# A change to a kernel

A Trainium2 kernel in Tile. Each change is traced through the code before it is run; then its result is given, and at the end why.

## The inputs

From the reference program:

~~~python
D_MODEL = 1024
BATCH = 1
SEQ = 256
DEPTH = 2
N_A_LAYERS = DEPTH // 2
N_B_LAYERS = DEPTH - N_A_LAYERS
MLSTM_HEADS = 4
MLSTM_INNER = 2 * D_MODEL
MLSTM_HEAD_DIM = MLSTM_INNER // MLSTM_HEADS
CONV_WIDTH = 4
MLSTM_CHUNK = 128
ATTN_HEADS = 16
ATTN_HEAD_DIM = D_MODEL // ATTN_HEADS
MOBA_BLOCK = 256
MOBA_TOPK = 3
MOBA_QCHUNK = 32
N_EXPERTS = 16
N_GROUPS = 4
EXPERTS_PER_GROUP = N_EXPERTS // N_GROUPS
MOE_TOPK = 2
D_FF_EXPERT = 512
MOE_ROW_BLOCK = 256
DEEPNORM_ALPHA = (2.0 * DEPTH) ** 0.25
DEEPNORM_BETA = (8.0 * DEPTH) ** -0.25
LN_EPS = 1e-5
N_MOD_PER_LAYER = 6
kernel_name = 'hybrid_mlstm_moba_groupmoe'
~~~

The reference program's inputs, by name, type and shape:

~~~text
x: float32 [1, 256, 1024]
c: float32 [1, 1024]
w_ada: float32 [1024, 14336]
b_ada: float32 [14336]
ln_g: float32 [2, 2, 1024]
ln_b: float32 [2, 2, 1024]
a_w_in: float32 [1, 1024, 4096]
a_conv_w: float32 [1, 4, 2048]
a_conv_b: float32 [1, 2048]
a_wq: float32 [1, 4, 512, 512]
a_wk: float32 [1, 4, 512, 512]
a_wv: float32 [1, 4, 512, 512]
a_w_if: float32 [1, 2048, 8]
a_b_if: float32 [1, 8]
a_gn_g: float32 [1, 2048]
a_skip: float32 [1, 2048]
a_w_out: float32 [1, 2048, 1024]
b_w_kv: float32 [1024, 2048]
b_wq: float32 [1, 1024, 1024]
b_wo: float32 [1, 1024, 1024]
moe_w_router: float32 [1024, 16]
moe_b_router: float32 [16]
moe_w_gate: float32 [2, 16, 1024, 512]
moe_w_up: float32 [2, 16, 1024, 512]
moe_w_down: float32 [2, 16, 512, 1024]
~~~

## The kernel

This version passes the check below. Parts that the changes do not touch are left out, as marked.

~~~python
from collections import deque
from contextlib import ExitStack
import numpy as np
import concourse.bass as bass
import concourse.tile as tile
from concourse import mybir
F32 = mybir.dt.float32
F32R = mybir.dt.float32r
BF16 = mybir.dt.bfloat16
I32 = mybir.dt.int32
AF = mybir.ActivationFunctionType
OP = mybir.AluOpType
AX = mybir.AxisListType
PSUM = bass.MemoryType.PSUM
P = 128
D = 1024
S = 256
NT = S // P
KD = D // P
DI = 2048
KI = DI // P
NH = 4
DH = DI // NH
AH = 16
E = 16
NG = 4
F = 512
SLOTS = 64
ALPHA = (2.0 * 2) ** 0.25
EPS = 1e-5
RING = 10
RING2 = 9
RATE = (1.0, 1.2, 1.2)
ON_PE = ()
AHEAD = 100
POOL_LO = 2
QZ = 3
AT = 3
BACC = dict(dynamic_dma_scratch_size=1024)
BIG = 1e30
def _columns(groups):
    at, span, o = {}, [], 0
    for g, names in enumerate(groups):
        o0 = o
        for n, w in names:
            at[n] = (g, o - o0, w)
            o += w
        span.append((o0, o - o0))
    return at, span, o
PC, PC_SPAN, NPC = _columns(((("c", KD), ("bada", 112), ("lng", 32), ("lnb", 32), ("wr", KD * E), ("br", E)),
                             (("cb", KI), ("gn", KI), ("skip", KI), ("cw", 4 * KI), ("wif", KI * 8), ("bif", 2))))
CS, CS_SPAN, NCS = _columns(((("ident", P), ("iota", SLOTS), ("idx", E), ("sel4", 32), ("selr", E)),
# ... lines 53 to 57 left out
    def put(name, v):
        g, o, w = CS[name]
        o += CS_SPAN[g][0]
        a[:, o:o + w] = v
# ... lines 62 to 82 left out
def body(tc, **aps):
    with ExitStack() as ctx:
        _body(ctx, tc, **aps)
def _body(ctx, tc, x, w_ada, a_w_in, a_wq, a_wk, a_wv, a_w_out, b_w_kv, b_wq, b_wo, moe_w_gate, moe_w_up,
          moe_w_down, pc, rows, cst, out):
    nc = tc.nc
    V, A, G, T = nc.vector, nc.scalar, nc.gpsimd, nc.tensor
    keep = ctx.enter_context(tc.tile_pool(name="keep", bufs=1))
    small = ctx.enter_context(tc.tile_pool(name="small", bufs=2))
    ring = ctx.enter_context(tc.tile_pool(name="ring", bufs=RING))
    psA = ctx.enter_context(tc.tile_pool(name="psA", bufs=4, space=PSUM))
    psB = ctx.enter_context(tc.tile_pool(name="psB", bufs=4, space=PSUM))
    def bankA(name):
        return psA.tile([P, 512], F32, tag="A", name=name)
    def bankB(name):
        return psB.tile([P, 512], F32, tag="B", name=name)
    cs = {0: keep.tile([P, CS_SPAN[0][1]], F32, name="cs")}
    pk = {0: keep.tile([P, PC_SPAN[0][1]], F32, name="pk")}
    xt = keep.tile([P, NT, D], F32, name="xt")
    rw = keep.tile([P, P], F32, name="rw")
# ... lines 103 to 109 left out
    def C(name):
        g, o, w = CS[name]
        return cs[g][:, o:o + w]
    def K(name):
        g, o, w = PC[name]
        return pk[g][:, o:o + w]
    def load_group(pool, tiles, spans, src, g):
        o, w = spans[g]
        tiles[g] = pool.tile([P, w], F32, name=f"group{len(tiles)}_{w}")
        A.dma_start(tiles[g], src[:, o:o + w])
    ident = C("ident")
    more = []
    work = []
    count = [0]
    def piece(name, src):
        count[0] += 1
        q = RING2 / (RING + RING2)
        pool = more[0] if more and int(count[0] * q) != int((count[0] - 1) * q) else ring
        t = pool.tile([P, 2048], F32, tag="w", name=name)
        v = t.rearrange("p (a b) -> p a b", b=src.shape[1])
        nc.sync.dma_start(v, src.rearrange("(k p) n -> p k n", p=P))
        return v
    def cols(w, j, name):
        v = [piece(f"{name}_{i}", w[512 * i:512 * i + 512, 512 * j:512 * j + 512]) for i in range(2)]
        return lambda k: v[k // 4][:, k % 4, :]
    turn = [0]
    def split(pool, src, name, n=512):
        hi = pool.tile([P, n], F32R, tag="whi", name=f"{name}h")
        lo = pool.tile([P, n], F32R, tag="wlo", name=f"{name}l")
        turn[0] += 1
        A.copy(hi, src)
        (G if turn[0] % POOL_LO == 0 else V).tensor_tensor(lo, src, hi.bitcast(F32), op=OP.subtract)
        return hi, lo
    def split_at(tile_, src):
        A.copy(tile_[:, 0, :], src)
        V.tensor_tensor(tile_[:, 1, :], src, tile_[:, 0, :].bitcast(F32), op=OP.subtract)
        return tile_[:, 0, :], tile_[:, 1, :]
    def split_to(hi, lo, src):
        A.copy(hi, src)
        V.tensor_tensor(lo, src, hi.bitcast(F32), op=OP.subtract)
    def mm3(ps, l, r, start, stop):
        T.matmul(ps, l[0], r[0], start=start, stop=False, skip_group_check=True)
        T.matmul(ps, l[0], r[1], start=False, stop=False, skip_group_check=True)
        T.matmul(ps, l[1], r[0], start=False, stop=stop, skip_group_check=True)
    def dense_cm(pool, w, ks, act, banks, name, part=None):
        for i, k in enumerate(ks):
            if part is not None and i not in part:
                continue
            pump()
            with tc.high_priority(AHEAD):
                hi, lo = split(pool, w(k), f"{name}{k}")
            h, l = act(i)
            for c in range(4):
                o = banks[c // 2][:, 256 * (c % 2):256 * (c % 2) + 256]
                mm3(o, (hi[:, P * c:P * c + P], lo[:, P * c:P * c + P]), (h, l), i == 0 and c % 2 == 0, i == len(ks) - 1)
    def dense_tm(pool, w, ks, act, banks, name):
        for i, k in enumerate(ks):
            pump()
            with tc.high_priority(AHEAD):
                wp = split(pool, w(k), f"{name}{k}")
            for t in range(NT):
                mm3(banks[t], act(i, t), wp, i == 0, i == len(ks) - 1)
    mod = keep.tile([P, 14, KD], F32, name="mod")
    coef = keep.tile([P, 8, KD], F32, name="coef")
    csil = keep.tile([P, KD], F32, name="csil")
    epsc = keep.tile([P, 1], F32, name="epsc")
    ones = keep.tile([P, 32], F32, name="ones")
# ... lines 177 to 180 left out
    before = keep.tile([P, P], BF16, name="before")
    onesq = keep.tile([P, P], BF16, name="onesq")
    G.memset(onesq, 1.0)
    def is_gate(j):
        return j < 12 and j % 3 == 2
    def ada_columns(j, hf, mr):
        pt = bankB(f"adat{j}_{hf}")
        q = slice(64 * hf, 64 * hf + 64)
        for b in range(2):
            T.transpose(pt[:, 64 * b:64 * b + 64], mr[q, P * b:P * b + P], ident[q, q])
        k = 4 * hf
        V.tensor_tensor(mod[:, j, k:k + 4].rearrange("p (g b) -> p b g", b=2),
                        pt[:, 0:P].rearrange("p (b g z) -> p b g z", b=2, g=2)[:, :, :, 0],
                        K("bada")[:, 8 * j + k:8 * j + k + 4].rearrange("p (g b) -> p b g", b=2), op=OP.add)
    def ada_load(j, hf, i):
        return piece(f"ada{j}_{hf}_{i}", w_ada[512 * i:512 * i + 512, D * j + 512 * hf:D * j + 512 * hf + 512])
    def ada_sum(j, hf, red, accs):
        ps = bankB(f"adaps{j}_{hf}")
        for z in range(2):
            o = ps[64 * hf + 32 * z:64 * hf + 32 * z + 32, 0:256]
            for q, a in enumerate(accs):
                T.matmul(o, red, a[:, 256 * z:256 * z + 256], start=(q == 0), stop=(q == len(accs) - 1 and not is_gate(j)))
            if is_gate(j):
                for y in range(2):
                    r = 64 + 8 * (j // 3) + 4 * hf + 2 * z + y
                    T.matmul(o[:, P * y:P * y + P], ident[:, r:r + 32], rw, start=False, stop=(y == 1))
        if not is_gate(j):
            mr = small.tile([P, 256], F32, tag="cv", name=f"mr{j}_{hf}")
        elif hf == 0:
            mr = gaterow[j] = keep.tile([P, 256], F32, tag=f"mr{j % 2}", name=f"mr{j}")
        else:
            mr = gaterow[j]
        q = slice(64 * hf, 64 * hf + 64)
        A.copy(mr[q, :], ps[q, 0:256])
        return mr
    def ada_columns(j, hf, mr):
        pt = bankB(f"adat{j}_{hf}")
        q = slice(64 * hf, 64 * hf + 64)
        for b in range(2):
            T.transpose(pt[:, 64 * b:64 * b + 64], mr[q, P * b:P * b + P], ident[q, q])
        k = 4 * hf
        V.tensor_tensor(mod[:, j, k:k + 4].rearrange("p (g b) -> p b g", b=2),
                        pt[:, 0:P].rearrange("p (b g z) -> p b g z", b=2, g=2)[:, :, :, 0],
                        K("bada")[:, 8 * j + k:8 * j + k + 4].rearrange("p (g b) -> p b g", b=2), op=OP.add)
    def ada_end(j, hf, red, accs, delay):
        mr = ada_sum(j, hf, red, accs)
        for _ in range(delay):
            yield 0
        if not is_gate(j):
            ada_columns(j, hf, mr)
    def ada_steps(j, hf, nacc=1, delay=8):
        acc = [work[0].tile([P, 512], F32, tag="adacc", name=f"adacc{j}_{hf}_{i}") for i in range(nacc)]
# ... lines 233 to 243 left out
        for _ in range(delay):
            yield 0
        yield from ada_end(j, hf, ones, acc, delay // 4)
    def ada_pe(j, hf, delay=2):
# ... lines 248 to 253 left out
        pr = work[0].tile([P, 512], F32, tag="adacc", name=f"adapr{j}_{hf}")
        A.copy(pr, ps)
        yield 8
        for _ in range(delay):
            yield 0
        yield from ada_end(j, hf, C("sel4"), [pr], delay)
    def run_all(g):
        for _ in g:
            pass
# ... lines 263 to 265 left out
    def step(g):
        try:
            return next(g)
        except StopIteration:
            return None
    def pump():
        for g in list(tail):
            if step(g) is None:
                tail.remove(g)
        rate[1] = min(rate[1] + rate[0], 4.0)
        while todo and rate[1] >= 1:
            r = step(todo[0])
            if r:
                rate[1] -= r
            else:
                tail.append(todo.popleft())
    def ada_all():
        for q in (tail, todo):
            while q:
                run_all(q.popleft())
    def queue(js, r):
        rate[0] = r
        todo.extend((ada_pe if j in ON_PE else ada_steps)(j, hf) for j in js for hf in range(2))
    def gate_rows(j):
        gt = keep.tile([P, D], F32, tag="gate", name=f"gate{j}")
        for h in range(2):
            pg = bankB(f"adag{j}_{h}")
            for g in range(2):
                q = 2 * h + g
                T.matmul(pg[:, 256 * g:256 * g + 256], ident[:, 32 * q:32 * q + 1].to_broadcast([P, P]), gaterow[j],
                         start=True, stop=True)
            A.activation(gt[:, 512 * h:512 * h + 512], pg, AF.Identity, bias=ones[:, 0:1])
        return gt
    def coefs(i, ln, jsh, ks=slice(0, KD)):
        sc = coef[:, 2 * i, :]
        sh = coef[:, 2 * i + 1, :]
        V.tensor_scalar(sc[:, ks], mod[:, jsh + 1, ks], 1.0, None, op0=OP.add)
        if ln is None:
            V.tensor_copy(sh[:, ks], mod[:, jsh, ks])
        else:
            V.tensor_tensor(sh, sc, K("lnb")[:, 8 * ln:8 * ln + 8], op=OP.mult)
            V.tensor_tensor(sh, sh, mod[:, jsh, :], op=OP.add)
            V.tensor_tensor(sc, sc, K("lng")[:, 8 * ln:8 * ln + 8], op=OP.mult)
        return sc, sh
    def ln_rows(ln, pool, tag, scale):
        t = pool.tile([P, 2, D], F32, tag=tag, name=f"lnrow{ln}")
        for q in range(2):
            for h in range(2):
                A.activation(t[:, q, 512 * h:512 * h + 512], ln_bank(ln, q, h, bankB), AF.Copy, scale=scale)
        return t
    def ln_bank(ln, q, h, bank):
        pg = bank(f"lnps{ln}_{q}_{h}")
        for z in range(4):
            r = 32 * q + 8 * ln + 4 * h + z
            T.matmul(pg[:, P * z:P * z + P], ident[:, r:r + 1].to_broadcast([P, P]), rw, start=True, stop=True)
        return pg
    def modulated(src, emit, name, k2s=range(KD // 2)):
        for k2 in k2s:
            pt = bankB(f"{name}{k2}")
            for kk in range(2):
                k = 2 * k2 + kk
                for t in range(NT):
                    T.transpose(pt[:, 256 * kk + P * t:256 * kk + P * t + P], src[:, t, P * k:P * k + P], ident)
            for kk in range(2):
                emit(2 * k2 + kk, pt[:, 256 * kk:256 * kk + 256], k2 % 2)
    def affine(dst, ps, sc, sh, k, odd):
        if odd:
            V.tensor_scalar(dst, ps, sc[:, k:k + 1], sh[:, k:k + 1], op0=OP.mult, op1=OP.add)
        else:
            A.activation(dst, ps, AF.Identity, bias=sh[:, k:k + 1], scale=sc[:, k:k + 1])
    def affine_split(hi, lo, sc, sh, nm):
        def emit(k, ps, odd):
            t = small.tile([P, S], F32, tag="cv", name=f"{nm}{k}")
            affine(t, ps, sc, sh, k, odd)
            split_to(hi[:, k, :], lo[:, k, :], t)
        return emit
    def rstd_of(dst, var):
        A.activation(dst, var, AF.Sqrt, bias=epsc)
        V.reciprocal(dst, dst)
    def add_gated(t, h, y, gate, name):
        c = slice(512 * h, 512 * h + 512)
        tmp = small.tile([P, 512], F32, tag="lntmp", name=f"lntmp{name}{t}{h}")
        V.tensor_tensor(tmp, y, gate[:, c], op=OP.mult)
        V.tensor_tensor(xt[:, t, c], xt[:, t, c], tmp, op=OP.add)
    def ln_stats(t, y, gate, name):
        st = small.tile([P, 2, 6], F32, tag="lnst", name=f"lnst{name}{t}")
        mv = small.tile([P, 2], F32, tag="lnmv", name=f"lnmv{name}{t}")
        rs = small.tile([P, 1], F32, tag="lnrs", name=f"lnrs{name}{t}")
        for h in range(2):
            if y is not None:
                add_gated(t, h, y[h], gate, name)
            V.bn_stats(st[:, h, :], xt[:, t, 512 * h:512 * h + 512])
        V.bn_aggr(mv, st)
        rstd_of(rs, mv[:, 1:2])
        return mv[:, 0:1], rs
    def normalise(t, st, on_act=False):
        if on_act:
            nb = small.tile([P, 1], F32, tag="lnnb", name=f"lnnb{count[0]}_{t}")
            V.scalar_tensor_tensor(nb, st[0], -1.0, st[1], op0=OP.mult, op1=OP.mult)
            A.activation(xt[:, t, :], xt[:, t, :], AF.Identity, bias=nb, scale=st[1])
            return
        V.tensor_scalar(xt[:, t, :], xt[:, t, :], st[0], st[1], op0=OP.subtract, op1=OP.mult)
    def ln_affine(row):
        for t in range(NT):
            G.tensor_tensor(xt[:, t, :], xt[:, t, :], row[:, 0, :], op=OP.mult)
            G.tensor_tensor(xt[:, t, :], xt[:, t, :], row[:, 1, :], op=OP.add)
    actx = ExitStack()
    pa = actx.enter_context(tc.tile_pool(name="pa", bufs=1))
    work.append(actx.enter_context(tc.tile_pool(name="worka", bufs=2)))
    ph = pa.tile([P, KD, S], F32R, name="hh")
    pl_ = pa.tile([P, KD, S], F32R, name="hl")
    xc = pa.tile([P, KI, S], F32, name="xc")
    vall = pa.tile([P, NH, NT, DH], F32, tag="vall", name="vall")
    sT = pa.tile([P, NH, 384], F32, name="sT")
    load_group(pa, pk, PC_SPAN, pc, 1)
    wif = pa.tile([P, KI, 32], F32, name="wif")
    G.memset(wif, 0.0)
    G.tensor_copy(wif[:, :, 0:8], K("wif").rearrange("p (k j) -> p k j", j=8))
    wsp = actx.enter_context(tc.tile_pool(name="wsp", bufs=5))
    cw = K("cw").rearrange("p (j k) -> p j k", j=4)
    win = {}
    banks = [[(bankA, bankB)[h // 2](f"xm{h}_{i}") for i in range(2)] for h in range(3)]
    hact = lambda k: (ph[:, k, :], pl_[:, k, :])
    def xm_dense(h, w, banks, part):
        dense_cm(wsp, w, range(KD), hact, banks, f"win{h}_", part)
    sc, sh = coef[:, 0, :], mod[:, 0, :]
    def start_ada(q):
        ps = bankB(f"adas{q}")
        for m in (1, 0):
            w = piece(f"ada{m}_{q}", w_ada[:, D * m + 256 * q:D * m + 256 * q + 256])
            acc = work[0].tile([P, 2, 256], F32, tag="adacc", name=f"adacc{m}_{q}")
            for k in range(KD):
                a, c = acc[:, k % 2, :], csil[:, k:k + 1]
                if k < 2:
                    V.tensor_scalar(a, w[:, k, :], c, None, op0=OP.mult)
                else:
                    V.scalar_tensor_tensor(a, w[:, k, :], c, a, op0=OP.mult, op1=OP.add)
            for i in range(2):
                T.matmul(ps[32 * m:32 * m + 32, 0:256], ones, acc[:, i, :], start=(i == 0), stop=(i == 1))
        mr = small.tile([P, 256], F32, tag="cv", name=f"mrs{q}")
        A.copy(mr[0:64, :], ps[0:64, 0:256])
        pt = bankB(f"adat{q}")
        for b in range(2):
# ... lines 409 to 413 left out
        modulated(xt, affine_split(ph, pl_, sc, sh, "aff0_"), f"tx{q}", range(q, q + 1))
    def start_loads(q):
        v = piece(f"win01_{q}", a_w_in[256 * q:256 * q + 256, 0:1024])
        for k in range(2):
            for h in range(2):
                win[h, 2 * q + k] = v[:, k, 512 * h:512 * h + 512]
        if q % 2 == 0:
            v = piece(f"win2_{q}", a_w_in[256 * q:256 * q + 512, 1024:1536])
            for k in range(4):
                win[2, 2 * q + k] = v[:, k, :]
        if q == 1:
            A.dma_start(cs[0][:, P:], cst[:, P:CS_SPAN[0][1]])
            load_group(pa, cs, CS_SPAN, cst, 1)
            A.dma_start(rw[0:96, :], rows)
            G.tensor_copy(before, C("before"))
    def start_dense(q, hs=range(3)):
        for h in hs:
            xm_dense(h, lambda k: win[h, k], banks[h], range(2 * q, 2 * q + 2))
    start_ada(0)
    start_loads(0)
# ... lines 434 to 439 left out
    def xm_part(h, banks=None):
        if banks is None:
            banks = [bankA(f"xm{h}_{i}") for i in range(2)]
            xm_dense(h, cols(a_w_in, h, f"win{h}"), banks, None)
        xm = pa.tile([P, 4, 3 + S], F32, tag="xm", name=f"xm{h}")
        G.memset(xm[:, :, 0:3], 0.0)
        for i in range(2):
            A.copy(xm[:, 2 * i:2 * i + 2, 3:3 + S], banks[i].rearrange("p (a b) -> p a b", a=2))
        mh = pa.tile([P, 4, S], F32R, tag="mh", name=f"mh{h}")
        ml = pa.tile([P, 4, S], F32R, tag="ml", name=f"ml{h}")
        split_to(mh, ml, xm[:, :, 3:3 + S])
        cv = pa.tile([P, 4, S], F32, tag="q", name=f"cv{h}")
        for j in range(4):
            for c in range(4):
                n = 4 * h + c
                if j == 0:
                    V.tensor_scalar(cv[:, c, :], xm[:, c, 0:S], cw[:, 0, n:n + 1], K("cb")[:, n:n + 1], op0=OP.mult, op1=OP.add)
                else:
                    V.scalar_tensor_tensor(cv[:, c, :], xm[:, c, j:j + S], cw[:, j, n:n + 1], cv[:, c, :], op0=OP.mult, op1=OP.add)
        A.activation(xc[:, 4 * h:4 * h + 4, :], cv, AF.Silu)
        ch = pa.tile([P, 4, S], F32R, tag="ch", name=f"ch{h}")
        cl = pa.tile([P, 4, S], F32R, tag="cl", name=f"cl{h}")
        split_to(ch, cl, xc[:, 4 * h:4 * h + 4, :])
        return mh, ml, ch, cl
    def qkv_part(h, parts):
        mh, ml, ch, cl = parts
        wv, wq, wk = [(lambda v: lambda k: v[:, k, :])(piece(f"w{n}{h}", w[h])) for n, w in (("v", a_wv), ("q", a_wq), ("k", a_wk))]
        banks = [bankA(f"v{h}_{t}") for t in range(NT)]
        dense_tm(wsp, wv, range(4), lambda k, t: (mh[:, k, P * t:P * t + P], ml[:, k, P * t:P * t + P]), banks, f"wv{h}_")
        for t in range(NT):
            A.copy(vall[:, h, t, :], banks[t])
        qT = pa.tile([P, 4, S], F32, tag="q", name=f"qT{h}")
        kT = pa.tile([P, 4, S], F32, tag="k", name=f"kT{h}")
        for nm, w, dst in (("q", wq, qT), ("k", wk, kT)):
            banks = [bankA(f"{nm}{h}_{i}") for i in range(2)]
            dense_cm(wsp, w, range(4), lambda k: (ch[:, k, :], cl[:, k, :]), banks, f"w{nm}{h}_")
            for i in range(2):
                pv = banks[i].rearrange("p (a b) -> p a b", a=2)
                A.copy(dst[:, 2 * i:2 * i + 2, :], pv)
        ps = bankB(f"sps{h}")
        for k in range(4):
            T.matmul(ps[:, 0:S], kT[:, k, 0:P], qT[:, k, :], start=(k == 0), stop=(k == 3))
        for k in range(4):
            T.matmul(ps[:, S:384], kT[:, k, P:S], qT[:, k, P:S], start=(k == 0), stop=(k == 3))
        A.activation(sT[:, h, :], ps[:, 0:384], AF.Copy, scale=DH ** -0.5)
    def gates_part():
# ... lines 486 to 489 left out
        sif = pa.tile([P, S], F32, name="sif")
        V.tensor_copy(sif, pif[:, 0:S])
        pg2 = bankB("pgates")
        T.matmul(pg2[0:NH, 0:S], C("self")[:, 0:4], sif, start=True, stop=True)
        T.matmul(pg2[0:NH, S:2 * S], C("self")[:, 4:8], sif, start=True, stop=True)
        r1 = [small.tile([NH, 2, S], F32, tag="lntmp", name=f"grow{i}") for i in range(2)]
        gi, gf, ge, gu = [r1[i // 2][:, i % 2, :] for i in range(4)]
        gl, gd = [small.tile([NH, S], F32, tag="cv", name=f"growa{i}") for i in range(2)]
        gb, gz = [work[0].tile([NH, 384], F32, tag="arg", name=f"growb{i}")[:, 0:S] for i in range(2)]
        gg, gm = ge, gu
        V.tensor_scalar(gi, pg2[0:NH, 0:S], K("bif")[0:NH, 0:1], None, op0=OP.add)
        V.tensor_scalar(gf, pg2[0:NH, S:2 * S], K("bif")[0:NH, 1:2], None, op0=OP.add)
        V.scalar_tensor_tensor(ge, gf, -1.0, gf, op0=OP.mult, op1=OP.min)
        A.activation(ge, ge, AF.Exp)
        V.tensor_scalar(gu, ge, 1.0, None, op0=OP.add)
        A.activation(gl, gu, AF.Ln)
        V.tensor_scalar(gd, gu, -1.0, None, op0=OP.add)
        V.tensor_tensor(gd, ge, gd, op=OP.subtract)
        V.reciprocal(gu, gu)
        V.tensor_tensor(gd, gd, gu, op=OP.mult)
        V.tensor_tensor(gl, gl, gd, op=OP.add)
        V.scalar_tensor_tensor(gf, gf, 0.0, gl, op0=OP.min, op1=OP.subtract)
        G.memset(gz, 0.0)
        V.tensor_tensor_scan(gb, gf, gz, 0.0, op0=OP.add, op1=OP.add)
        V.tensor_tensor(gg, gi, gb, op=OP.subtract)
        gM = pa.tile([P, S], F32, name="gM")
        G.memset(gM, 0.0)
        V.tensor_tensor_scan(gM[0:NH, :], gg, gz, 0.0, op0=OP.max, op1=OP.max)
        V.tensor_tensor(gm, gb, gM[0:NH, :], op=OP.add)
        A.activation(gm, gm, AF.Exp, scale=-1.0)
        pcol = bankB("pgcol")
        for t in range(NT):
            T.transpose(pcol[:, 8 * t:8 * t + 4], gg[:, P * t:P * t + P], ident[0:NH, 0:NH])
            T.transpose(pcol[:, 8 * t + 4:8 * t + 8], gm[:, P * t:P * t + P], ident[0:NH, 0:NH])
        gcol = pa.tile([P, NT, 8], F32, name="gcol")
        V.tensor_copy(gcol, pcol[:, 0:16].rearrange("p (t j) -> p t j", t=2))
        return gM, gcol
    def decay_part(h, gM, gcol):
        hide = C("hide")
        pm = bankB(f"pm{h}")
        T.matmul(pm[:, 0:S], ident[:, h:h + 1].to_broadcast([P, P]), gM, start=True, stop=True)
        arg = work[0].tile([P, 384], F32, tag="arg", name=f"arg{h}")
        V.scalar_tensor_tensor(arg[:, 0:S], pm[:, 0:S], gcol[:, 0, h:h + 1], hide, op0=OP.subtract, op1=OP.max)
        V.scalar_tensor_tensor(arg[:, S:384], pm[:, P:S], gcol[:, 1, h:h + 1], hide[:, 0:P], op0=OP.subtract, op1=OP.max)
        A.activation(arg, arg, AF.Exp, scale=-1.0)
        V.tensor_tensor(sT[:, h, :], sT[:, h, :], arg, op=OP.mult)
    start_dense(3, range(1))
    parts = xm_part(0, banks[0])
    start_dense(3, range(1, 3))
    queue((2, 3, 4, 5, 12, 13, 6, 7), RATE[0])
    for h in range(1, NH):
        nxt = xm_part(h, banks[h] if h < 3 else None)
        qkv_part(h - 1, parts)
        parts = nxt
    gM, gcol = gates_part()
    qkv_part(NH - 1, parts)
    zs = {}
    def z_dense(h, part):
        if h not in zs:
            zs[h] = cols(a_w_in, 4 + h, f"wz{h}"), [(bankA if h < 2 else bankB)(f"z{h}_{i}") for i in range(2)]
        dense_cm(wsp, zs[h][0], range(KD), hact, zs[h][1], f"wz{h}_", part)
    def z_out(h):
        sz = pa.tile([P, 4, S], F32, tag=("q", "k")[h % 2], name=f"sz{h}")
        for i in range(2):
            A.activation(sz[:, 2 * i:2 * i + 2, :], zs[h][1][i].rearrange("p (a b) -> p a b", a=2), AF.Silu)
        return sz
    def z_part(h):
        z_dense(h, range(KD))
        return z_out(h)
    rate[0] = RATE[1]
    sz = {0: z_part(0)}
    for h in range(NH):
        decay_part(h, gM, gcol)
    pd = bankB("pd")
    for h in range(NH):
        T.matmul(pd[32 * h:32 * h + 32, 0:S], ones, sT[:, h, 0:S], start=True, stop=False)
        T.matmul(pd[32 * h:32 * h + 32, P:S], ones, sT[:, h, S:384], start=False, stop=True)
    dr = small.tile([P, S], F32, tag="cv", name="denrow")
    A.copy(dr, pd[:, 0:S])
    pdt = bankB("pdt")
    for t in range(NT):
        T.transpose(pdt[:, P * t:P * t + P], dr[:, P * t:P * t + P], ident)
    den = pa.tile([P, NT, NH], F32, name="den")
    pdv = pdt[:, 0:S].rearrange("p (t h z) -> p t h z", t=NT, h=NH)[:, :, :, 0]
    V.scalar_tensor_tensor(den, pdv, -1.0, gcol[:, :, 4:8], op0=OP.mult, op1=OP.max)
    V.tensor_tensor(den, den, pdv, op=OP.max)
    V.reciprocal(den, den)
    den2 = pa.tile([P, NT, NH], F32, name="den2")
    V.tensor_tensor(den2, den, den, op=OP.mult)
    def num_part(h):
        nums = []
        for t in range(NT):
            pn = bankB(f"num{h}_{t}")
            src = [(0, sT[:, h, P * t:P * t + P])] + ([(1, sT[:, h, S:384])] if t else [])
            for i, (s_, l) in enumerate(src):
                T.matmul(pn, l, vall[:, h, s_, :], start=(i == 0), stop=(i == len(src) - 1))
            nums.append(pn)
        mv = small.tile([P, NT, 2], F32, tag="gnmv", name=f"gnmv{h}")
        for t in range(NT):
            st = small.tile([P, 6], F32, tag="gnst", name=f"gnst{h}_{t}")
            V.bn_stats(st, nums[t])
            V.bn_aggr(mv[:, t, :], st)
        sg = small.tile([P, NT], F32, tag="sg", name=f"sg{h}")
# ... lines 593 to 595 left out
        hn = pa.tile([P, NT, DH], F32, tag="ch", name=f"hn{h}")
        nb = small.tile([P, NT], F32, tag="gnnb", name=f"gnnb{h}")
# ... lines 598 to 601 left out
    def act_part(h, hn):
        ah = pa.tile([P, 4, S], F32R, tag=("mh", "cl")[h % 2], name=f"ah{h}")
        al = pa.tile([P, 4, S], F32R, tag=("ml", "xm")[h % 2], name=f"al{h}")
        for c2 in range(2):
# ... lines 606 to 610 left out
            for c in range(2):
                n = 4 * h + 2 * c2 + c
                u = small.tile([P, S], F32, tag="cv", name=f"u{n}")
# ... lines 614 to 618 left out
    def wout_load(h):
        return [piece(f"wout{h}_{hf}", a_w_out[512 * h:512 * h + 512, 512 * hf:512 * hf + 512]) for hf in range(2)]
    def wout_part(h, w, ahl):
        ws = {}
        late = pa.tile([P, 4, 2, 512], F32R, tag="vall", name="wlate") if h == 3 else None
        for hf in range(2):
            for k in range(4):
                pump()
                src = w[hf][:, k, :]
                ws[k, hf] = split_at(late[:, k], src) if h == 3 and hf == 0 else split(wsp, src, f"wo{h}_{k}{hf}")
            if h < 3:
                for t in range(NT):
                    for k in range(4):
                        mm3(yA[t][hf], tuple(a[:, k, P * t:P * t + P] for a in ahl), ws[k, hf], h == 0 and k == 0, False)
        if h == 3:
            ada_all()
            gate = gate_rows(2)
            for t in range(NT):
                for hf in range(2):
                    for k in range(4):
                        mm3(yA[t][hf], tuple(a[:, k, P * t:P * t + P] for a in ahl), ws[k, hf], False, k == 3)
            return gate
    hn = num_part(0)
    ahl = act_part(0, hn)
    sz[1] = z_part(1)
    yA = [[bankA(f"y{t}_{hf}") for hf in range(2)] for t in range(NT)]
    for h in range(NH):
        w = wout_load(h)
        if h + 1 < NH:
            nxt = act_part(h + 1, num_part(h + 1))
        gate = wout_part(h, w, ahl)
        if h + 2 < NH:
            sz[h + 2] = z_part(h + 2)
        ahl = nxt
    actx.close()
    def moe(layer, y, gate1, last):
        ln0 = 2 * layer
        jm = 6 * layer + 3
        with ExitStack() as mc:
            more.append(mc.enter_context(tc.tile_pool(name=f"ring2{layer}", bufs=RING2)))
            mc.callback(more.clear)
            pm = mc.enter_context(tc.tile_pool(name=f"pm{layer}", bufs=1))
            p2 = mc.enter_context(tc.tile_pool(name=f"pmd{layer}", bufs=2))
            sc, sh = coefs(1, ln0, jm)
            wr = pm.tile([P, KD, 32], F32, name=f"wr{layer}")
            G.memset(wr, 0.0)
            wk = K("wr").rearrange("p (k e) -> p k e", e=E)
            V.tensor_tensor(wr[:, :, 0:E], wk, sc.unsqueeze(2).to_broadcast([P, KD, E]), op=OP.mult)
            pl = bankB(f"pl{layer}")
            for k in range(KD):
                T.matmul(pl[:, 0:NT * E].rearrange("p (t e) -> p t e", t=NT), sh[:, k:k + 1].to_broadcast([P, P]),
                         wk[:, k, :].unsqueeze(1).to_broadcast([P, NT, E]), start=(k == 0), stop=False, skip_group_check=True)
            xT = pm.tile([P, NT, KD, P], F32, tag="xe", name=f"xT{layer}")
            xh = pm.tile([P, NT, D], F32R, name=f"xh{layer}")
            xl = pm.tile([P, NT, D], F32R, name=f"xl{layer}")
            for t in range(NT):
# ... lines 675 to 685 left out
                lr = small.tile([P, P], F32, tag="cv", name=f"lr{layer}_{t}")
# ... lines 687 to 691 left out
            def sm(nm, shape, dt=F32):
                return pm.tile([P] + shape, dt, name=f"{nm}_{layer}")
            def bc(t, n):
                return t.unsqueeze(len(t.shape)).to_broadcast(list(t.shape) + [n])
# ... lines 696 to 703 left out
            for t in range(NT):
                V.scalar_tensor_tensor(ss[:, t, :], pe[:, t, :], s2[:, t:t + 1], K("br"), op0=OP.mult, op1=OP.add)
            def losses(dst, s):
                for d, ge, lt in ((1, 0, 1), (2, 2, 2), (3, 1, 0)):
                    V.tensor_tensor(dst[:, :, d:4, ge], s[:, :, 0:4 - d], s[:, :, d:4], op=OP.is_ge)
                    V.tensor_tensor(dst[:, :, 0:4 - d, lt], s[:, :, 0:4 - d], s[:, :, d:4], op=OP.is_lt)
# ... lines 710 to 736 left out
            W = sm("W", [NT, E])
# ... lines 738 to 743 left out
            def onehot(q):
                oh = ohs[q] = p2.tile([P, NT, 4, SLOTS], F32R, tag="oh", name=f"onehot{layer}_{q}")
                for t in range(NT):
                    V.tensor_tensor(oh[:, t], bc(pos[:, t, 4 * q:4 * q + 4], SLOTS),
                                    C("iota").unsqueeze(1).to_broadcast([P, 4, SLOTS]), op=OP.is_equal)
# ... lines 749 to 757 left out
            def slots(t, e, n):
                return ohs[e // 4][:, t, e % 4:e % 4 + n, :].rearrange("p e s -> p (e s)")
            def gather(q):
                xe = pm.tile([P, KD, 256], F32, tag="xe", name=f"xe{layer}_{q}")
# ... lines 762 to 775 left out
            def slots_T(b):
                pt = bankB(f"oT{layer}_{b}")
                for t in range(NT):
                    T.transpose(pt[:, P * t:P * t + P], slots(t, 2 * b, 2).bitcast(F32), ident)
                for t in range(NT):
                    T.matmul(pt[:, 256:256 + E], slots(t, 2 * b, 2).bitcast(F32), W[:, t, :], start=(t == 0), stop=(t == NT - 1))
                ohT[b] = p2.tile([P, S], F32R, tag="ohT", name=f"ohT{layer}_{b}")
                V.tensor_copy(ohT[b], pt[:, 0:S])
                for z in range(2):
                    V.tensor_copy(wsl[64 * z:64 * z + 64, b:b + 1], pt[64 * z:64 * z + 64, 256 + 2 * b + z:257 + 2 * b + z])
            def expert_loads(b, ws, n):
                for i in range(len(ws), n):
                    e, z = 2 * b + i % 2, (i // 2) % 2
                    if i < 8:
                        w = (moe_w_gate, moe_w_up)[i // 4]
                        ws.append(piece(f"w{layer}_{b}_{i}", w[layer, e, 512 * z:512 * z + 512, :]))
                    else:
                        ws.append(piece(f"w{layer}_{b}_{i}", moe_w_down[layer, e, :, 512 * z:512 * z + 512]))
                return ws
            def experts(b, xe, ws, between=None):
# ... lines 796 to 804 left out
                a = pm.tile([P, F], F32, tag="a", name=f"a{layer}_{b}")
# ... lines 806 to 810 left out
                aT = pm.tile([P, 4, P], F32, tag="aT", name=f"aT{layer}_{b}")
                A.copy(aT, pt.rearrange("p (k s) -> p k s", k=4))
                for h in range(2):
# ... lines 814 to 819 left out
                    yh = p2.tile([P, 512], F32R, tag="yh", name=f"yh{layer}_{b}_{h}")
                    yl = p2.tile([P, 512], F32R, tag="yl", name=f"yl{layer}_{b}_{h}")
# ... lines 822 to 828 left out
            def overflow():
                with tc.tile_pool(name=f"ov{layer}", bufs=1) as po_:
                    h2 = pm.tile([P, KD, S], F32, tag="xe", name=f"oh2_{layer}")
                    for t in range(NT):
                        for h in range(2):
                            c = slice(512 * h, 512 * h + 512)
                            tmp = small.tile([P, 512], F32, tag="lntmp", name=f"oxh{layer}_{t}{h}")
# ... lines 836 to 841 left out
                    cnt = po_.tile([P, 1], F32, name=f"ocnt{layer}")
                    V.memset(cnt, 0.0)
                    with tc.For_i(0, E, 1) as e:
                        sel = po_.tile([P, E], F32, name=f"osel{layer}")
                        wc = po_.tile([P, NT], F32, name=f"owc{layer}")
                        V.tensor_scalar(sel, C("idx"), cnt, None, op0=OP.is_equal)
                        V.tensor_scalar(cnt, cnt, 1.0, None, op0=OP.add)
                        for t in range(NT):
                            s2 = po_.tile([P, E], F32, name=f"os2{layer}_{t}")
                            V.tensor_tensor(s2, W2[:, t, :], sel, op=OP.mult)
                            V.tensor_reduce(wc[:, t:t + 1], s2, axis=AX.X, op=OP.add)
                        for t in range(NT):
                            pg = bankA(f"opg{layer}_{t}")
                            pu = bankA(f"opu{layer}_{t}")
                            for ps, w in ((pg, moe_w_gate), (pu, moe_w_up)):
                                for k in range(KD):
                                    wt = small.tile([P, 512], F32, tag="lntmp", name=f"ow{layer}")
                                    nc.sync.dma_start(wt, w[layer, bass.ds(e, 1), P * k:P * k + P, :].rearrange("a p n -> p (a n)"))
                                    T.matmul(ps, h2[:, k, P * t:P * t + P], wt, start=(k == 0), stop=(k == KD - 1))
                            a = pm.tile([P, F], F32, tag="a", name=f"oa{layer}_{t}")
# ... lines 862 to 866 left out
                            aT = pm.tile([P, 4, P], F32, tag="aT", name=f"oaT{layer}_{t}s")
                            V.tensor_copy(aT, pt.rearrange("p (k s) -> p k s", k=4))
                            for h in range(2):
                                py = bankA(f"opy{layer}_{t}{h}")
                                for k in range(4):
                                    wt = small.tile([P, 512], F32, tag="lntmp", name=f"ow{layer}")
# ... lines 873 to 876 left out
                                tmp = small.tile([P, 512], F32, tag="lntmp", name=f"oy{layer}_{t}{h}")
# ... lines 878 to 882 left out
            def between():
                nonlocal gate
                slots_T(0)
                for h in range(2):
                    for q, (a, b) in enumerate(((OP.mult, OP.mult), (OP.mult, OP.add))):
                        pg = ln_bank(ln0, q, h, bankB)
                        for t in range(NT):
                            x_ = xt[:, t, 512 * h:512 * h + 512]
                            V.scalar_tensor_tensor(x_, (x_, pg)[q], ALPHA, (pg, x_)[q], op0=a, op1=b)
                gate = gate_rows(jm + 2)
            for b in range(E // 2):
                experts(b, xe, ws, None if b else between)
                if b + 1 == E // 2:
                    break
                ws, ws2 = expert_loads(b + 1, ws2, 12), []
                if b == AT:
                    ws2 = expert_loads(b + 2, [], RING + RING2 - 13)
                    n = nc.values_load(mxi[0:1, 0:1], min_val=0, max_val=S)
                    with tc.If(n > SLOTS):
                        overflow()
                if b % 2:
# ... lines 904 to 908 left out
            for t in range(NT):
                st = ln_stats(t, None, None, f"n{layer}")
                if last:
                    for h in range(2):
                        c = slice(512 * h, 512 * h + 512)
                        V.scalar_tensor_tensor(xt[:, t, c], xt[:, t, c], st[0], row[0][h], op0=OP.subtract, op1=OP.mult)
                    for h in range(2):
                        c = slice(512 * h, 512 * h + 512)
                        V.scalar_tensor_tensor(xt[:, t, c], xt[:, t, c], st[1], row[1][h], op0=OP.mult, op1=OP.add)
                    nc.sync.dma_start(out[P * t:P * t + P, :], xt[:, t, :])
                else:
                    normalise(t, st)
    moe(0, yA, gate, False)
    bctx = ExitStack()
    pb = bctx.enter_context(tc.tile_pool(name="pb", bufs=1))
    work[0] = bctx.enter_context(tc.tile_pool(name="workb", bufs=2))
    pb3 = bctx.enter_context(tc.tile_pool(name="pb3", bufs=3))
    pbh = bctx.enter_context(tc.tile_pool(name="pbh", bufs=1))
    wsp = bctx.enter_context(tc.tile_pool(name="wspb", bufs=4))
    qh = pb.tile([P, KD, S], F32R, name="qh")
    ql = pb.tile([P, KD, S], F32R, name="ql")
    kh = pb.tile([P, KD, S], F32R, name="kh")
    kl = pb.tile([P, KD, S], F32R, name="kl")
# ... lines 932 to 934 left out
    kT = pbh.tile([P, KD, S], F32, tag="kT", name="bkT")
    vv = pbh.tile([P, NT, D], F32, tag="vv", name="bv")
    qzs = [pb.tile([P, 2, 2, S], F32, name=f"qz{i}") for i in range(QZ)]
# ... lines 938 to 942 left out
    def k_part(i):
        w = cols(b_w_kv, i, f"wk_{i}")
        banks = [bankA(f"bk{i}_{c}") for c in range(2)]
        dense_cm(wsp, w, range(KD), lambda k: (kh[:, k, :], kl[:, k, :]), banks, f"bk{i}_")
        for c in range(2):
            A.copy(kT[:, 4 * i + 2 * c:4 * i + 2 * c + 2, :], banks[c].rearrange("p (a b) -> p a b", a=2))
    def v_part(i):
        w = cols(b_w_kv, 2 + i, f"wv_{i}")
        banks = [bankA(f"bv{i}_{t}") for t in range(NT)]
        dense_tm(wsp, w, range(KD), lambda k, t: (kh[:, k, P * t:P * t + P], kl[:, k, P * t:P * t + P]), banks, f"bv{i}_")
        for t in range(NT):
            A.copy(vv[:, t, 512 * i:512 * i + 512], banks[t])
    def q_part(i):
        w = cols(b_wq, i, f"wq_{i}")
        banks = [bankA(f"bq{i}_{c}") for c in range(2)]
        dense_cm(wsp, w, range(KD), lambda k: (qh[:, k, :], ql[:, k, :]), banks, f"bq{i}_")
        for c2 in range(2):
            pv = banks[c2].rearrange("p (a b) -> p a b", a=2)
            qz = qzs[(2 * i + c2) % QZ]
            V.tensor_scalar(qz[0:64, 0], pv[0:64], 0.125, None, op0=OP.mult)
            V.tensor_scalar(qz[64:128, 1], pv[64:128], 0.125, None, op0=OP.mult)
    def scores(e):
        qz = qzs[(e // 2) % QZ]
        sb = pb3.tile([P, 2, 384], F32, tag="sb", name=f"sb{e}")
# ... lines 967 to 972 left out
        mx = small.tile([P, NT, 2], F32, tag="mx", name=f"mx{e}")
        sm_ = small.tile([P, NT, 2], F32, tag="smx", name=f"smx{e}")
# ... lines 975 to 980 left out
        for t, par, c in parts:
            (G if t else V).tensor_scalar(sb[:, par, c], sb[:, par, c], sm_[:, t, par:par + 1], 0.0, op0=OP.mult, op1=OP.add)
        return sb
    def attend(e, sb):
        po = bankA(f"bo{e}")
        for par in range(2):
            h = 2 * e + par
            pt = bankB(f"bp{h}")
            for i in range(3):
                T.transpose(pt[:, P * i:P * i + P], sb[:, par, P * i:P * i + P], ident)
            pT = pb3.tile([P, 384], F32, tag="pT", name=f"bpT{h}")
            A.copy(pT, pt[:, 0:384])
            T.matmul(po[64 * par:64 * par + 64, 0:S], vv[:, 0, 64 * h:64 * h + 64], pT[:, 0:S], start=True, stop=False)
            T.matmul(po[64 * par:64 * par + 64, P:S], vv[:, 1, 64 * h:64 * h + 64], pT[:, S:384], start=False, stop=True)
        A.copy(oh_[:, e, :], po[:, 0:S])
        V.tensor_tensor(ol_[:, e, :], po[:, 0:S], oh_[:, e, :].bitcast(F32), op=OP.subtract)
    queue((8, 9, 10, 11), RATE[2])
    k_part(0)
    modulated(xt, affine_split(qh, ql, scq, shq, "affq"), "tq")
    ln_affine(ln_rows(1, pbh, "oh", ALPHA))
    oh_ = pbh.tile([P, KD, S], F32R, tag="oh", name="oh_")
    ol_ = pbh.tile([P, KD, S], F32R, name="ol_")
# ... lines 1003 to 1025 left out
    w = [cols(b_wo, hf, f"wo_{hf}") for hf in range(2)]
    def wo_mm(t, hf, k, wp):
        mm3(yB[t][hf], (oh_[:, k, P * t:P * t + P], ol_[:, k, P * t:P * t + P]), wp, k == 0, k == KD - 1)
    for k in range(4):
        for hf in range(2):
            pump()
            wp = split(wsp, w[hf](k), f"bo{hf}_{k}")
            for t in range(NT):
                wo_mm(t, hf, k, wp)
    wps = {}
    late = [pbh.tile([P, 2, 2, 512], F32R, tag=n, name=f"{n}_wo") for n in ("kT", "vv")]
    for hf in range(2):
        for k in range(4, KD):
            pump()
            wps[k, hf] = split(wsp, w[hf](k), f"bo{hf}_{k}") if hf else split_at(late[(k - 4) // 2][:, k % 2], w[hf](k))
    ada_all()
    gate = gate_rows(8)
    for t in range(NT):
        for hf in range(2):
            for k in range(4, KD):
                wo_mm(t, hf, k, wps[k, hf])
    bctx.close()
    moe(1, yB, gate, True)
_BIG = ['x', 'w_ada', 'a_w_in', 'a_wq', 'a_wk', 'a_wv', 'a_w_out', 'b_w_kv', 'b_wq', 'b_wo', 'moe_w_gate', 'moe_w_up',
        'moe_w_down']
_OUT = (S, D)
def lay_out(inputs):
    i = {k: np.ascontiguousarray(v) for k, v in inputs.items()}
    arr = {n: i[n] for n in _BIG}
    arr["x"] = i["x"].reshape(S, D)
    for n in ('a_w_in', 'a_wq', 'a_wk', 'a_wv', 'a_w_out', 'b_wq', 'b_wo'):
        arr[n] = i[n][0]
    ch = lambda a: np.moveaxis(a.reshape(-1, a.shape[-1] // P, P), 2, 0).reshape(P, -1)
    ck = lambda a: np.moveaxis(a.reshape(-1, P, a.shape[-1]), 1, 0).reshape(P, -1)
    b = np.zeros((P, 2), np.float32)
    b[:NH] = i["a_b_if"][0].reshape(2, NH).T
    parts = dict(c=ch(i["c"]), bada=ch(i["b_ada"][None]), lng=ch(i["ln_g"].reshape(4, D)), lnb=ch(i["ln_b"].reshape(4, D)),
                 cb=ch(i["a_conv_b"]), gn=ch(i["a_gn_g"]), skip=ch(i["a_skip"]), cw=ch(i["a_conv_w"][0]),
# ... lines 1064 to 1068 left out
def kernel(**inputs):
# ... lines 1070 to 1074 left out
    for n, a in arr.items():
        feeds[f"in_{n}_dram"] = a
        args[n] = nc.dram_tensor(f"in_{n}_dram", a.shape, mybir.dt.from_np(a.dtype), kind="ExternalInput").ap()
    args["out"] = nc.dram_tensor("out_0_dram", _OUT, F32, kind="ExternalOutput").ap()
    with tile.TileContext(nc) as tc:
        body(tc, **args)
    r = _run(nc, [feeds], core_ids=[0])
    return r.results[0]["out_0_dram"].reshape(1, S, D)
~~~

## The check

Each version is built for the chip and then run in the instruction-level simulator with its race detector on. The run must end, and the outputs must be finite and agree with the reference within bounds. A version can fail by a data race, a semaphore race, a deadlock, NaN or inf, wrong values, a read of memory that it has not written, or a refusal by the build. The simulator fills memory that was never written with NaN and refuses most reads of bytes that still belong to an earlier tile. Tile gives a tile its slot at its first write; tiles of one tag take their slots in the order in which the code first writes them, while other ready work may be reordered; a deadlock over slots is found when the kernel is built. The race detector takes semaphore waits and drains, with what follows from them, as order. Queue order serves between TensorE's matmuls and transposes, except in the row-tile case below; on another engine it does not order a compute instruction's write after an earlier compute instruction's read, whatever the distance. It also counts as data races, when nothing orders them, two engines on one PSUM bank and 32-partition quadrant, reads included; two matmuls from different row tiles of one tiling mode into one bank and quadrant; and two Pool instructions in which different Q7 cores both read or both write the same 16 partitions, the cores being counted from each operand's start partition. A wait on an engine's compute instruction covers its earlier compute instructions. Most reads of SBUF or PSUM bytes last written under another tensor's name are refused, padding included.

## Change 1, to the kernel above

~~~diff
--- before.py
+++ after.py
@@ -31,9 +31,11 @@
 RING = 10
 RING2 = 9
 RATE = (1.0, 1.2, 1.2)
-ON_PE = ()
+ON_PE = (2, 4, 12, 6, 9, 11)
+WA = 3
+WB = 3
 AHEAD = 100
-POOL_LO = 2
+POOL_LO = 1000
 QZ = 3
 AT = 3
 BACC = dict(dynamic_dma_scratch_size=1024)
@@ -131,19 +133,16 @@
         return v
     def cols(w, j, name):
         v = [piece(f"{name}_{i}", w[512 * i:512 * i + 512, 512 * j:512 * j + 512]) for i in range(2)]
-        return lambda k: v[k // 4][:, k % 4, :]
+        return lambda k: v[k // 4][:, k % 4:k % 4 + 2, :]
     turn = [0]
-    def split(pool, src, name, n=512):
-        hi = pool.tile([P, n], F32R, tag="whi", name=f"{name}h")
-        lo = pool.tile([P, n], F32R, tag="wlo", name=f"{name}l")
+    def split(pool, src, name, dst=None):
+        if dst is None:
+            dst = pool.tile([P, 2, 2, 512], F32R, tag="whl", name=name)
         turn[0] += 1
-        A.copy(hi, src)
-        (G if turn[0] % POOL_LO == 0 else V).tensor_tensor(lo, src, hi.bitcast(F32), op=OP.subtract)
-        return hi, lo
-    def split_at(tile_, src):
-        A.copy(tile_[:, 0, :], src)
-        V.tensor_tensor(tile_[:, 1, :], src, tile_[:, 0, :].bitcast(F32), op=OP.subtract)
-        return tile_[:, 0, :], tile_[:, 1, :]
+        with tc.high_priority(AHEAD):
+            A.copy(dst[:, 0], src)
+            (G if turn[0] % POOL_LO == 0 else V).tensor_tensor(dst[:, 1], src, dst[:, 0].bitcast(F32), op=OP.subtract)
+        return [(dst[:, 0, i, :], dst[:, 1, i, :]) for i in range(2)]
     def split_to(hi, lo, src):
         A.copy(hi, src)
         V.tensor_tensor(lo, src, hi.bitcast(F32), op=OP.subtract)
@@ -152,23 +151,28 @@
         T.matmul(ps, l[0], r[1], start=False, stop=False, skip_group_check=True)
         T.matmul(ps, l[1], r[0], start=False, stop=stop, skip_group_check=True)
     def dense_cm(pool, w, ks, act, banks, name, part=None):
-        for i, k in enumerate(ks):
+        for i in range(0, len(ks), 2):
             if part is not None and i not in part:
                 continue
             pump()
-            with tc.high_priority(AHEAD):
-                hi, lo = split(pool, w(k), f"{name}{k}")
-            h, l = act(i)
-            for c in range(4):
-                o = banks[c // 2][:, 256 * (c % 2):256 * (c % 2) + 256]
-                mm3(o, (hi[:, P * c:P * c + P], lo[:, P * c:P * c + P]), (h, l), i == 0 and c % 2 == 0, i == len(ks) - 1)
+            ws = split(pool, w(ks[i]), f"{name}{ks[i]}")
+            for z in range(2):
+                if z:
+                    pump()
+                hi, lo = ws[z]
+                h, l = act(i + z)
+                for c in range(4):
+                    o = banks[c // 2][:, 256 * (c % 2):256 * (c % 2) + 256]
+                    mm3(o, (hi[:, P * c:P * c + P], lo[:, P * c:P * c + P]), (h, l), i + z == 0 and c % 2 == 0, i + z == len(ks) - 1)
     def dense_tm(pool, w, ks, act, banks, name):
-        for i, k in enumerate(ks):
+        for i in range(0, len(ks), 2):
             pump()
-            with tc.high_priority(AHEAD):
-                wp = split(pool, w(k), f"{name}{k}")
-            for t in range(NT):
-                mm3(banks[t], act(i, t), wp, i == 0, i == len(ks) - 1)
+            ws = split(pool, w(ks[i]), f"{name}{ks[i]}")
+            for z in range(2):
+                if z:
+                    pump()
+                for t in range(NT):
+                    mm3(banks[t], act(i + z, t), ws[z], i + z == 0, i + z == len(ks) - 1)
     mod = keep.tile([P, 14, KD], F32, name="mod")
     coef = keep.tile([P, 8, KD], F32, name="coef")
     csil = keep.tile([P, KD], F32, name="csil")
@@ -381,7 +385,7 @@
     wif = pa.tile([P, KI, 32], F32, name="wif")
     G.memset(wif, 0.0)
     G.tensor_copy(wif[:, :, 0:8], K("wif").rearrange("p (k j) -> p k j", j=8))
-    wsp = actx.enter_context(tc.tile_pool(name="wsp", bufs=5))
+    wsp = actx.enter_context(tc.tile_pool(name="wsp", bufs=WA))
     cw = K("cw").rearrange("p (j k) -> p j k", j=4)
     win = {}
     banks = [[(bankA, bankB)[h // 2](f"xm{h}_{i}") for i in range(2)] for h in range(3)]
@@ -414,13 +418,12 @@
         modulated(xt, affine_split(ph, pl_, sc, sh, "aff0_"), f"tx{q}", range(q, q + 1))
     def start_loads(q):
         v = piece(f"win01_{q}", a_w_in[256 * q:256 * q + 256, 0:1024])
-        for k in range(2):
-            for h in range(2):
-                win[h, 2 * q + k] = v[:, k, 512 * h:512 * h + 512]
+        for h in range(2):
+            win[h, 2 * q] = v[:, :, 512 * h:512 * h + 512]
         if q % 2 == 0:
             v = piece(f"win2_{q}", a_w_in[256 * q:256 * q + 512, 1024:1536])
-            for k in range(4):
-                win[2, 2 * q + k] = v[:, k, :]
+            for k in range(0, 4, 2):
+                win[2, 2 * q + k] = v[:, k:k + 2, :]
         if q == 1:
             A.dma_start(cs[0][:, P:], cst[:, P:CS_SPAN[0][1]])
             load_group(pa, cs, CS_SPAN, cst, 1)
@@ -463,7 +466,7 @@
         return mh, ml, ch, cl
     def qkv_part(h, parts):
         mh, ml, ch, cl = parts
-        wv, wq, wk = [(lambda v: lambda k: v[:, k, :])(piece(f"w{n}{h}", w[h])) for n, w in (("v", a_wv), ("q", a_wq), ("k", a_wk))]
+        wv, wq, wk = [(lambda v: lambda k: v[:, k:k + 2, :])(piece(f"w{n}{h}", w[h])) for n, w in (("v", a_wv), ("q", a_wq), ("k", a_wk))]
         banks = [bankA(f"v{h}_{t}") for t in range(NT)]
         dense_tm(wsp, wv, range(4), lambda k, t: (mh[:, k, P * t:P * t + P], ml[:, k, P * t:P * t + P]), banks, f"wv{h}_")
         for t in range(NT):
@@ -495,7 +498,7 @@
         r1 = [small.tile([NH, 2, S], F32, tag="lntmp", name=f"grow{i}") for i in range(2)]
         gi, gf, ge, gu = [r1[i // 2][:, i % 2, :] for i in range(4)]
         gl, gd = [small.tile([NH, S], F32, tag="cv", name=f"growa{i}") for i in range(2)]
-        gb, gz = [work[0].tile([NH, 384], F32, tag="arg", name=f"growb{i}")[:, 0:S] for i in range(2)]
+        gb, gz = [small.tile([NH, 384], F32, tag="lntmp", name=f"growb{i}")[:, 0:S] for i in range(2)]
         gg, gm = ge, gu
         V.tensor_scalar(gi, pg2[0:NH, 0:S], K("bif")[0:NH, 0:1], None, op0=OP.add)
         V.tensor_scalar(gf, pg2[0:NH, S:2 * S], K("bif")[0:NH, 1:2], None, op0=OP.add)
@@ -528,7 +531,7 @@
         hide = C("hide")
         pm = bankB(f"pm{h}")
         T.matmul(pm[:, 0:S], ident[:, h:h + 1].to_broadcast([P, P]), gM, start=True, stop=True)
-        arg = work[0].tile([P, 384], F32, tag="arg", name=f"arg{h}")
+        arg = small.tile([P, 384], F32, tag="lntmp", name=f"arg{h}")
         V.scalar_tensor_tensor(arg[:, 0:S], pm[:, 0:S], gcol[:, 0, h:h + 1], hide, op0=OP.subtract, op1=OP.max)
         V.scalar_tensor_tensor(arg[:, S:384], pm[:, P:S], gcol[:, 1, h:h + 1], hide[:, 0:P], op0=OP.subtract, op1=OP.max)
         A.activation(arg, arg, AF.Exp, scale=-1.0)
@@ -620,12 +623,12 @@
         return [piece(f"wout{h}_{hf}", a_w_out[512 * h:512 * h + 512, 512 * hf:512 * hf + 512]) for hf in range(2)]
     def wout_part(h, w, ahl):
         ws = {}
-        late = pa.tile([P, 4, 2, 512], F32R, tag="vall", name="wlate") if h == 3 else None
+        late = pa.tile([P, 2, 2, 2, 512], F32R, tag="vall", name="wlate") if h == 3 else None
         for hf in range(2):
-            for k in range(4):
+            for k in range(0, 4, 2):
                 pump()
-                src = w[hf][:, k, :]
-                ws[k, hf] = split_at(late[:, k], src) if h == 3 and hf == 0 else split(wsp, src, f"wo{h}_{k}{hf}")
+                pump()
+                ws[k, hf], ws[k + 1, hf] = split(wsp, w[hf][:, k:k + 2, :], f"wo{h}_{k}{hf}", late[:, k // 2] if h == 3 and hf == 0 else None)
             if h < 3:
                 for t in range(NT):
                     for k in range(4):
@@ -924,7 +927,7 @@
     work[0] = bctx.enter_context(tc.tile_pool(name="workb", bufs=2))
     pb3 = bctx.enter_context(tc.tile_pool(name="pb3", bufs=3))
     pbh = bctx.enter_context(tc.tile_pool(name="pbh", bufs=1))
-    wsp = bctx.enter_context(tc.tile_pool(name="wspb", bufs=4))
+    wsp = bctx.enter_context(tc.tile_pool(name="wspb", bufs=WB))
     qh = pb.tile([P, KD, S], F32R, name="qh")
     ql = pb.tile([P, KD, S], F32R, name="ql")
     kh = pb.tile([P, KD, S], F32R, name="kh")
@@ -988,7 +991,7 @@
             pt = bankB(f"bp{h}")
             for i in range(3):
                 T.transpose(pt[:, P * i:P * i + P], sb[:, par, P * i:P * i + P], ident)
-            pT = pb3.tile([P, 384], F32, tag="pT", name=f"bpT{h}")
+            pT = work[0].tile([P, 384], F32, tag="pT", name=f"bpT{h}")
             A.copy(pT, pt[:, 0:384])
             T.matmul(po[64 * par:64 * par + 64, 0:S], vv[:, 0, 64 * h:64 * h + 64], pT[:, 0:S], start=True, stop=False)
             T.matmul(po[64 * par:64 * par + 64, P:S], vv[:, 1, 64 * h:64 * h + 64], pT[:, S:384], start=False, stop=True)
@@ -1026,18 +1029,20 @@
     w = [cols(b_wo, hf, f"wo_{hf}") for hf in range(2)]
     def wo_mm(t, hf, k, wp):
         mm3(yB[t][hf], (oh_[:, k, P * t:P * t + P], ol_[:, k, P * t:P * t + P]), wp, k == 0, k == KD - 1)
-    for k in range(4):
+    for k in range(0, 4, 2):
         for hf in range(2):
             pump()
-            wp = split(wsp, w[hf](k), f"bo{hf}_{k}")
-            for t in range(NT):
-                wo_mm(t, hf, k, wp)
+            pump()
+            for z, wp in enumerate(split(wsp, w[hf](k), f"bo{hf}_{k}")):
+                for t in range(NT):
+                    wo_mm(t, hf, k + z, wp)
     wps = {}
     late = [pbh.tile([P, 2, 2, 512], F32R, tag=n, name=f"{n}_wo") for n in ("kT", "vv")]
     for hf in range(2):
-        for k in range(4, KD):
+        for k in range(4, KD, 2):
             pump()
-            wps[k, hf] = split(wsp, w[hf](k), f"bo{hf}_{k}") if hf else split_at(late[(k - 4) // 2][:, k % 2], w[hf](k))
+            pump()
+            wps[k, hf], wps[k + 1, hf] = split(wsp, w[hf](k), f"bo{hf}_{k}", None if hf else late[(k - 4) // 2])
     ada_all()
     gate = gate_rows(8)
     for t in range(NT):
~~~

### Trace

1. The diff, hunk by hunk.
- Constants: `ON_PE = (2, 4, 12, 6, 9, 11)`, `WA = 3`, `WB = 3`, `POOL_LO = 1000`. They select `ada_pe`, the pool depths and the engine of the low half.
- `cols` returns two k-slices, [P, 2, 512]. `split` writes one [P, 2, 2, 512] F32R tile of tag "whl" and returns two (hi, lo) pairs. `split_at` goes.
- `dense_cm` and `dense_tm` step i by 2 with an inner z; banks are unchanged.
- `wsp` takes `WA` buffers; `start_loads` stores pairs in `win`; the `qkv_part` lambdas give pairs.
- `gates_part`: `gb, gz` move from `work[0]` tag "arg" to `small` tag "lntmp".
- `decay_part`: `arg` makes the same move.
- `wout_part`: `late` is [P, 2, 2, 2, 512] and k steps by 2.
- Block B: `wspb` takes `WB`, `pT` moves to `work[0]`, and the `b_wo` loops go in pairs.

2. Split layout. `A.copy(dst[:, 0], src)` has dst [P, 2, 512] and src [P, 2, 512]. V then writes `dst[:, 1]` from src and `dst[:, 0].bitcast(F32)`, the same shapes, all in SBUF and all starting at partition 0. The return pairs `dst[:, 0, i, :]` with `dst[:, 1, i, :]`, the high and low parts of slice i. Both halves are written before any matmul that reads them, under the one tile's name, so Tile tracks the dependence. This closes by the return line.

3. Indices of the paired dense loops. With len(ks) = 8, i = 0, 2, 4, 6; `cols` gives v[0][:, 0:2], v[0][:, 2:4], v[1][:, 0:2], v[1][:, 2:4], none past 4. For `start_dense`, part = range(2q, 2q+2), so only i = 2q passes. Keys: `win[h, 2 * q]` for h = 0, 1 gives 0, 2, 4, 6; for h = 2, q = 0 stores 0 and 2, and q = 2 stores 4 and 6. All four trips find their keys.
The start flag is `i + z == 0 and c % 2 == 0`: once per bank, with c = 1 and 3 finding cleared bits and overwriting. The Trainium skill says `first_mm` clears a whole 2 KiB bank over the quadrants written, so this one clear per bank is the right idiom. Stop falls at i + z = 7. In `qkv_part` len is 4, with i = 0, 2 and slices 0:2 and 2:4. No fault here.

4. `WA = 3` slots of whl. Each `split` is consumed by the following matmuls before the next one in dense code. In `wout_part` with h < 3, each hf makes two tiles, consumed before the next hf, so at most two need to be held. With h = 3, hf = 0 goes to `late`; hf = 1 makes two tiles, held through `ada_all()` and `gate_rows(2)`. Two of three slots are held, and the printed ada code takes no whl tile. In the `b_wo` tail, hf = 1 with k = 4, 6 makes two of `WB` = 3. These fit.

5. `gates_part` slots. `small` is `tc.tile_pool(name="small", bufs=2)`, so tag "lntmp" has two slots. How many lntmp tiles are alive together? `r1 = [small.tile([NH, 2, S], F32, tag="lntmp", ...) for i in range(2)]` makes grow0 (gi, gf) and grow1 (ge, gu). The new line makes growb0 (gb) and growb1 (gz) with the same pool and tag. That is four tiles for two slots.
First writes in code order: `V.tensor_scalar(gi, ...)` gives grow0 a slot; `V.scalar_tensor_tensor(ge, ...)` gives grow1 the other; `G.memset(gz, 0.0)` is the first write of growb1; `V.tensor_tensor_scan(gb, gf, gz, ...)` is the first of growb0.

6. Can grow0 or grow1 be released before the memset? grow0 holds gf, read by that scan, and gi, read by `V.tensor_tensor(gg, gi, gb, op=OP.subtract)`. The scan needs gz, which needs growb1's slot. So grow0's last reader comes after the memset by data dependence.
grow1 holds `gg, gm = ge, gu`: gg is written after the scan, and both are read by `T.transpose(pcol[...], gg...)` and its partner for gm at the end. So grow1's release also comes after gz.
The memset waits for a slot, each slot waits for a release, and each release depends on the memset. Priority and reordering cannot change this, since the cycle runs through data. Before the change gb and gz had the separate "arg" tag with two slots of its own, and grow0 and grow1 filled lntmp exactly.

7. Does any escape exist? Slots are given per tile, at the first write; [NH, 384] tiles share lntmp's two slots with the [P, 512] ones, and occupying only four partitions does not pack them. Lines 486 to 489 are left out, but the printed lines alone give `small` two buffers and four simultaneous users. `gates_part()` is called unconditionally before `qkv_part(NH - 1, parts)`, so the path is always traced. The cycle stands.

8. `decay_part`: one `arg` at a time in lntmp, released after the multiply into `sT`. Over h = 0..3 it rotates through two slots; alone it would be sound.

9. Space. Block A: whl is 3 × 8192 = 24576 bytes against 5 × 4096 = 20480, so +4096, with the arg tag's 2 × 1536 = 3072 gone: +1024 net. Block B: 24576 against 4 × 4096 = 16384, +8192, and pT goes from 3 × 1536 to 2 × 1536, −1536: +6656 net. Left-out lines hold further tiles and column widths, so the totals cannot be formed; a refusal for space remains possible but unshown.

10. Remaining places. `late[:, k // 2]` of [P, 2, 2, 2, 512] is [P, 2, 2, 512], matching dst; 16 KiB equals vall's 4 × 2 × 512 × 4 bytes. `late[(k - 4) // 2]` for k = 4, 6 gives 0 and 1. `pT` in `work[0]` with two slots is consumed by its two matmuls. `ada_pe` is partly left out, so its body is not judged. `POOL_LO = 1000` leaves practically all low halves on V, which is legal.

11. Weighing. The slot cycle of steps 5 and 6 is certain on every schedule and is met while the kernel is built. The space question of step 9 and the unseen `ada_pe` are only possibilities. The forecast is a deadlock over the lntmp slots in `gates_part`.

Verdict before the run: it deadlocks (chance of passing: 4 in 100).

### Result

The version deadlocked.

~~~text
DeadlockException: Deadlock detected!
Tile adacc5_1_0_1711 (needed by I-1714, InstTensorScalarPtr from kernel.py::244) is waiting for a slot of tag 'adacc' of pool 'worka' (bufs=2); all of that tag's slots are held by adacc5_0_0_1589, adapr4_1_1393.
Tile growb1_1544 (needed by I-1557, InstMemset from kernel.py::515) is waiting for a slot of tag 'lntmp' of pool 'small' (bufs=2); all of that tag's slots are held by grow0_1539, grow1_1540.
Tile sz0_1913 (needed by I-1914, InstActivation from kernel.py::557) is waiting for a slot of tag 'q' of pool 'pa' (bufs=1); all of that tag's slots are held by qT3_1623.
Tile sz1_2164 (needed by I-2165, InstActivation from kernel.py::557) is waiting for a slot of tag 'k' of pool 'pa' (bufs=1); all of that tag's slots are held by kT3_1624.
Tile wo0_21_2283 (needed by I-2284, InstTensorCopy from kernel.py::143) is waiting for a slot of tag 'whl' of pool 'wsp' (bufs=3); all of that tag's slots are held by wo0_00_2229, wo0_01_2274, wo0_20_2237.
Tile wz2_1_2312 (needed by I-2313, InstDMACopy from kernel.py::132) is waiting for a slot of tag 'w' of pool 'ring' (bufs=10); all of that tag's slots are held by ada12_0_0_1860, ada12_0_1_1866, ada12_1_0_2067, ada12_1_1_2073, ada13_0_0_2233, ada13_0_1_2271, ada5_1_0_1712, ada5_1_1_1790, wout0_1_2173, wz2_0_2310.
If the tiles on a line above must be live at the same time, raise bufs= for their tag or give some of them another tag.
  line 1084, in kernel: with tile.TileContext(nc) as tc:
~~~

## Trying a fix

Steps 5 and 6 found this: growb1_1544, needed by InstMemset I-1557, waits for an lntmp slot of small (bufs=2), both held by grow0_1539 and grow1_1540. The pair gb and gz needs storage outside lntmp; tag xm of pa is idle between xm3 and al1.

~~~diff
--- before.py
+++ after.py
@@ -499,5 +499,6 @@
         gi, gf, ge, gu = [r1[i // 2][:, i % 2, :] for i in range(4)]
         gl, gd = [small.tile([NH, S], F32, tag="cv", name=f"growa{i}") for i in range(2)]
-        gb, gz = [small.tile([NH, 384], F32, tag="lntmp", name=f"growb{i}")[:, 0:S] for i in range(2)]
+        rb = pa.tile([NH, 2, S], F32, tag="xm", name="growb")
+        gb, gz = rb[:, 0, :], rb[:, 1, :]
         gg, gm = ge, gu
         V.tensor_scalar(gi, pg2[0:NH, 0:S], K("bif")[0:NH, 0:1], None, op0=OP.add)
~~~

The new tile waits only for the last readers of xm3, all traced before gates_part, so the memset can run; grow0 and grow1 fill lntmp alone and release it to arg0. Its 2048 bytes fit in xm's 4144, adding no space. Left are the paired pools' growth of 1024 and 6656 bytes and the partly unseen ada_pe, whose own waits the first deadlock may have hidden. Chance of passing: 72 in 100.

The patched version passed the check.

The run confirms that moving `gb, gz` out of "lntmp" removes the deadlock, and that space and `ada_pe` pass too; the patched version was not run on a chip. The patch cures the fault and keeps every other line of the change. It gives up a little freedom: the memset waits for xm3's last readers, and al1 for growb's. That "xm" is idle in between was read from printed lines only, so it partly guessed at left-out ones.

## Why change 1 failed

The rule is in the kernel's own pool and Tile's slot order: a tile that finds its tag full waits for a holder's release, and a holder whose last reader depends on the waiting tile never gives one. Before the change, `gb, gz` had two slots of tag "arg" in `work[0]`, so grow0 and grow1 filled "lntmp" without `gb` or `gz` waiting on them.

The message's other lines are likely knock-on: the patched version leaves those tags and their depths alone and passes.

On a chip. The build stops while the instructions are being ordered, so no program exists and nothing reaches a chip.

The trace in hindsight. The forecast of a deadlock over the lntmp slots was right, by the right cause. Steps 5 and 6 decided it, and both hold: step 5 counted four tiles against two slots, and step 6 followed both holders to releases that come after the memset.

The patched version settles step 9's open space question for this check: it differs from the failing version only in where `gb, gz` live, and adds no slot, so `WA`, `WB` and the moved `pT` and `arg` fitted. It also settles step 10's unseen `ada_pe`, for this check only. Step 4's count, that at most two whl tiles need to be held, stands. The message's three include wo0_01 of the next hf, and they are held likely because the stall upstream kept their matmuls from running.

To carry over. When a scratch tile is moved into another pool's tag, count the tiles of that tag that are live at the new tile's first write, and follow each holder to its last use, read or write. If every holder's last use depends on the new tile, a tag with no free slot deadlocks when the kernel is built.
